# A change to a kernel

A Trainium2 kernel in raw Bass. Each change is traced through the code before it is run; then its result is given, and at the end why.

## The inputs

From the reference program:

~~~python
D_MODEL = 1024
BATCH = 1
SEQ = 512
DEPTH = 4
N_MIXERS = 3
HEAD_DIM = 64
N_HEADS = D_MODEL // HEAD_DIM
Q_BLOCK = 128
NSA_KV_GROUPS = 4
NSA_CMP_LEN = 32
NSA_CMP_STRIDE = 16
NSA_CMP_HIDDEN = 256
NSA_SEL_LEN = 64
NSA_TOP_N = 16
NSA_WINDOW = 512
NSA_IN_DIM = N_HEADS * HEAD_DIM + 6 * NSA_KV_GROUPS * HEAD_DIM + 3 * N_HEADS
SB_IN_DIM = 3 * N_HEADS * HEAD_DIM
SWA_KV_HEADS = 2
SWA_WINDOW = 128
SWA_IN_DIM = (N_HEADS + 2 * SWA_KV_HEADS) * HEAD_DIM
D_FF = 2816
CONV_WIDTH = 3
RMS_EPS = 1e-6
NEG_INF = -1e30
SEL_FORCE = 1e4
N_NSA_LAYERS = (DEPTH + 2) // 3
N_SB_LAYERS = (DEPTH + 1) // 3
N_SWA_LAYERS = DEPTH // 3
kernel_name = "hybrid_nsa_stickbreak_swasink_convffn"
_drawn_inputs = setup_inputs
def setup_inputs(seed: int = 0) -> dict:
    key = jax.random.key(seed)
    ks = jax.random.split(key, 20)
    f32 = jnp.float32
    hd = N_HEADS * HEAD_DIM
    def nrm(k, shape, fan_in):
        return jax.random.normal(k, shape, f32) * fan_in ** -0.5
    return {
        'x': jax.random.normal(ks[0], (BATCH, SEQ, D_MODEL), f32),
        'norm_g': 1.0 + 0.1 * jax.random.normal(ks[1], (DEPTH, 4, D_MODEL), f32),
        'nsa_w_in': nrm(ks[2], (N_NSA_LAYERS, D_MODEL, NSA_IN_DIM), D_MODEL),
        'nsa_cmp_pos': 0.1 * jax.random.normal(ks[3], (N_NSA_LAYERS, 2, NSA_CMP_LEN, HEAD_DIM), f32),
        'nsa_cmp_w1': nrm(ks[4], (N_NSA_LAYERS, 2, NSA_CMP_LEN * HEAD_DIM, NSA_CMP_HIDDEN), NSA_CMP_LEN * HEAD_DIM),
        'nsa_cmp_w2': nrm(ks[5], (N_NSA_LAYERS, 2, NSA_CMP_HIDDEN, HEAD_DIM), NSA_CMP_HIDDEN),
        'nsa_w_out': nrm(ks[6], (N_NSA_LAYERS, hd, D_MODEL), hd),
        'sb_w_in': nrm(ks[7], (N_SB_LAYERS, D_MODEL, SB_IN_DIM), D_MODEL),
        'sb_w_out': nrm(ks[8], (N_SB_LAYERS, hd, D_MODEL), hd),
        'swa_w_in': nrm(ks[9], (N_SWA_LAYERS, D_MODEL, SWA_IN_DIM), D_MODEL),
        'swa_sinks': 0.5 * jax.random.normal(ks[10], (N_SWA_LAYERS, N_HEADS), f32),
        'swa_w_out': nrm(ks[11], (N_SWA_LAYERS, hd, D_MODEL), hd),
        'ffn_w_up': nrm(ks[12], (DEPTH, D_MODEL, 2 * D_FF), D_MODEL),
        'ffn_conv_w': nrm(ks[13], (DEPTH, CONV_WIDTH, 2 * D_FF), CONV_WIDTH),
        'ffn_conv_b': 0.02 * jax.random.normal(ks[14], (DEPTH, 2 * D_FF), f32),
        'ffn_w_down': nrm(ks[15], (DEPTH, D_FF, D_MODEL), D_FF),
    }
def setup_inputs(seed=0):
    import zlib
    import numpy as np
    out = dict(_drawn_inputs(seed))
    spreads = {}
    factors = {}
    for name, (base, spread) in spreads.items():
        noise = np.random.default_rng([zlib.crc32(name.encode()), seed]).standard_normal(out[name].shape)
        drawn = base * np.exp(spread * noise) if base else spread * noise
        out[name] = jnp.asarray(drawn.astype(out[name].dtype))
    for name, factor in factors.items():
        out[name] = (out[name] * factor).astype(out[name].dtype)
    return out
~~~

## The kernel

This version passes the check below. Parts that the changes do not touch are left out, as marked.

~~~python
from contextlib import ExitStack
import numpy as np
import concourse.bass as bass
from concourse import mybir
F32 = mybir.dt.float32
F32R = mybir.dt.float32r
ALU = mybir.AluOpType
ACT = mybir.ActivationFunctionType
AX_X = mybir.AxisListType.X
P = 128
D = 1024
T = 512
DC = D // P
TC = T // P
DEPTH = 4
# ... lines 16 to 20 left out
DFF = 2816
FC = DFF // P
# ... lines 23 to 29 left out
RING = 4
AHEAD = 3
UP_PANELS = FC // 2
# ... lines 33 to 41 left out
MIX_UNITS = {"nsa": 28, "sb": 24, "swa": 10}
class Marks:
    def __init__(self, sem, start=0):
        self.sem, self.n, self.off, self.first = sem, start, None, start
# ... lines 46 to 50 left out
        self.off, self.first, self.per = i * per, self.n, per
# ... lines 52 to 59 left out
        self.kinds = kinds
        self.mix_u, self.out_u, self.up_u, self.down_u = [], [], [], []
        self.mix_p, self.out_p, self.up_p, self.down_p = [], [], [], []
# ... lines 63 to 79 left out
def hybrid_layers(nc, ins, out, kinds=KIND):
    plan = Plan(kinds)
    base0 = (nc.sbuf_base + 63) // 64 * 64
    with ExitStack() as ctx:
        def sem(name):
            return ctx.enter_context(nc.semaphore(name))
        K = 1024
        A_ = 96 * K
        T_ = 184 * K
# ... lines 89 to 99 left out
        xh = fixed("xh", [P, DC, T], F32R)
        xl = fixed("xl", [P, DC, T], F32R)
        w_raw = fixed("w_raw", [P, RING, 1024], F32)
        w_hi = fixed("w_hi", [P, RING, 1024], F32R)
        w_lo = fixed("w_lo", [P, RING, 1024], F32R)
        small = Space(T_, 208 * K - 128)
        ones = small("ones", [P, P], F32)
        norm_g = small("norm_g", [P, DEPTH * 4, DC], F32)
# ... lines 108 to 118 left out
        sq = norm_t("sq", [P, 4, T], F32)
        ss = norm_t("ss", [P, T], F32)
        rn = norm_t("rn", [P, T], F32)
        dh = norm_t("dh", [P, 2, T], F32)
# ... lines 123 to 125 left out
        mix_u = Space(A_, T_)("mix_u", [P, DC, T], F32)
        ffn_u = Space(16 * K, 32 * K)("ffn_u", [P, DC, T], F32)
        psum = ctx.enter_context(nc.psum_tensor("psum", [P, 8, 512], F32))
        consts_landed = sem("consts_landed")
        conv_landed = sem("conv_landed")
        x_landed = [sem(f"x_landed{k}") for k in range(DC // 2)]
        raw_landed = [sem(f"raw_landed{k}") for k in range(RING)]
        hi_done = sem("hi_done")
        split_done = sem("split_done")
        bank_done = sem("bank_done")
        units_done = sem("units_done")
# ... lines 137 to 142 left out
        sq_done = sem("sq_done")
        ss_done = sem("ss_done")
        ssum_done = sem("ssum_done")
        r_done = sem("r_done")
        u_done = sem("u_done")
        dh_done = sem("dh_done")
        h_done = sem("h_done")
        xh_done = sem("xh_done")
        x_ready = sem("x_ready")
        sqh_done = sem("sqh_done")
        ssh_done = sem("ssh_done")
        rsum_done = sem("rsum_done")
        rsum_read = sem("rsum_read")
# ... lines 156 to 170 left out
        def panel_free(pe, p, i=None, step=0):
            if p >= 2:
                pe.wait_ge(evac_v, at(i, step, v_after[p - 1]))
                if s_after[p - 1]:
                    pe.wait_ge(evac_s, s_after[p - 1])
        def bank(p, o):
            return psum[:, 4 * (p % 2) + o, :]
        def load_unit(sp, src, u, i=None):
            if u >= RING or i is not None:
                sp.wait_ge(split_done, at(i, 4, u - RING + 1))
            sp.dma_start(w_raw[:, u % RING, :], src).then_inc(raw_landed[u % RING], 16)
        def load_units(sp, w, first, u0, count, done=0):
# ... lines 183 to 192 left out
        def split_hi(act, u, i=None):
            if u >= plan.units:
                return
            act.wait_ge(raw_landed[u % RING], at(i, 16, 16 * (u // RING + 1)))
            if u >= RING or i is not None:
                act.wait_ge(units_done, at(i, 4, u - RING + 1))
            nc.scalar.activation(w_hi[:, u % RING, :], w_raw[:, u % RING, :], ACT.Copy).then_inc(hi_done, 1)
        def split_lo(dve, u, i=None):
            if u >= plan.units:
                return
            dve.wait_ge(hi_done, at(i, 4, u + 1))
            nc.vector.tensor_tensor(w_lo[:, u % RING, :], w_raw[:, u % RING, :],
                                    w_hi[:, u % RING, :].bitcast(F32), ALU.subtract).then_inc(split_done, 1)
        def split_his(act, u, count):
            count = min(count, plan.units - AHEAD - u)
            turns = count // 4 if count >= 8 else 0
            if turns:
                with act.Fori(0, turns) as i:
                    for k in range(4):
                        split_hi(act, u + k + AHEAD, i)
            for k in range(4 * turns, count):
                split_hi(act, u + k + AHEAD)
        def split_los(dve, u, count):
            count = min(count, plan.units - AHEAD - u)
            turns = count // 4 if count >= 8 else 0
            if turns:
                with dve.Fori(0, turns) as i:
                    for k in range(4):
# ... lines 221 to 241 stand in the diff
                    before(j)
                pe.wait_ge(ready or x_ready, 8 * n + 2 * j + 2)
# ... lines 244 to 250 stand in the diff
            mm = nc.tensor.matmul(bank(p, 3), ones[:], ss[:], start=True, stop=True)
            if by_token:
                for t in range(TC):
                    mm = nc.tensor.matmul(bank(p, 2)[:, t:t + 1], ss[:, t * P:(t + 1) * P], ones[:, 0:1],
                                          start=(t == 0), stop=(t == TC - 1), skip_group_check=True)
            mm.then_inc(rsum_done, 1)
        def act_rb(act, ch, n, p, by_token):
            act.wait_ge(rsum_done, n + 1)
            if by_token:
                act.wait_ge(s_chain, ch.then(nc.scalar.activation(rt[:], bank(p, 2)[:, 0:TC], ACT.Ln, bias=eps[:], scale=1.0 / D)))
                nc.scalar.activation(rt[:], rt[:], ACT.Exp, scale=-0.5)
            a = nc.scalar.activation(rb[:], bank(p, 3), ACT.Ln, bias=eps[:], scale=1.0 / D)
# ... lines 263 to 288 stand in the diff
        def pool_sum_squares(pool, ch, s):
            pool.wait_ge(sq_done, 8 * s + 2)
            m = ch.then(nc.gpsimd.tensor_tensor(ss[:], sq[:, 0, :], sq[:, 1, :], ALU.add))
            pool.wait_ge(sq_done, 8 * s + 3)
            pool.wait_ge(g_chain, m)
            m = ch.then(nc.gpsimd.tensor_tensor(ss[:], ss[:], sq[:, 2, :], ALU.add))
            pool.wait_ge(sq_done, 8 * s + 4)
            pool.wait_ge(g_chain, m)
            nc.gpsimd.tensor_tensor(ss[:], ss[:], sq[:, 3, :], ALU.add).then_inc(ss_done, 1)
        def act_rn(act, ch, s, p):
            act.wait_ge(ssum_done, s + 1)
# ... lines 300 to 344 stand in the diff
            for c in range(2, DC):
                pool.wait_ge(sqh_done, 8 * (s + 1) + c + 1)
                pool.wait_ge(ssh_done, 8 * (s + 1) + c)
# ... lines 348 to 375 stand in the diff
            col = at(i, 4, 2 * p)
            if 0 in steps:
                if i is None or p == 0:
                    act.wait_ge(conv_landed, 32 * (l + 1))
                for q in (0, 1, 2, 3):
                    o = (0, 2, 1, 3)[q]
                    cc = col + (q // 2) + FC * (q % 2)
                    act.wait_ge(xo_done, n4 + (q + 1))
                    nc.scalar.activation(cv[:, o, :], xo[:, o, 2:T + 2], ACT.Identity, bias=conv_b[:, bass.ds(cc, 1)],
                                         scale=conv_w[:, 2, bass.ds(cc, 1)]).then_inc(tap_done, 1)
# ... lines 386 to 389 left out
            if 2 in steps:
                for a in range(2):
                    act.wait_ge(prod_done, n2 + (a + 1))
                    nc.scalar.activation(ah[:, bass.ds(col + a, 1), :], cv[:, 2 + a, :], ACT.Copy).then_inc(ah_done, 1)
        def dve_ffn_panel(dve, ch, l, p, i, steps):
# ... lines 395 to 398 left out
            if 0 in steps:
                dve.wait_ge(units_done, at(i, 8, plan.up_u[l] + 4 * (p + 1)))
                if l or p:
                    dve.wait_ge(conv_done, n4)
                for q in range(4):
# ... lines 404 to 406 left out
                    nc.vector.tensor_tensor(xo[:, o, 2:T + 2], bank(pp, o), rb[:], ALU.mult).then_inc(xo_done, 1)
                dve.wait_ge(xo_done, n4 + 4)
                dve.sem_inc(evac_v, 1)
            for a in range(2):
                if 1 + a in steps:
# ... lines 412 to 417 left out
                    for o, m in zip((a, 2 + a), marks):
                        cc = col + (a + FC * (o // 2))
                        dve.wait_ge(v_chain, m)
                        nc.vector.scalar_tensor_tensor(
                            cv[:, o, :], xo[:, o, 0:T], conv_w[:, 0, bass.ds(cc, 1)], cv[:, o, :], ALU.mult, ALU.add).then_inc(conv_done, 1)
            if 3 in steps:
                for a in range(2):
                    dve.wait_ge(ah_done, n2 + (a + 1))
                    nc.vector.tensor_tensor(al[:, bass.ds(col + a, 1), :], cv[:, 2 + a, :],
                                            ah[:, bass.ds(col + a, 1), :].bitcast(F32), ALU.subtract).then_inc(a_ready, 1)
        def pool_ffn(pool, l):
            with pool.Fori(0, UP_PANELS) as i:
                for a in range(2):
                    pool.wait_ge(silu_done, i * 2 + (2 * UP_PANELS * l + a + 1))
                    pool.wait_ge(conv_done, i * 4 + (4 * UP_PANELS * l + 2 * a + 2))
# ... lines 433 to 439 stand in the diff
            with act.Fori(0, (UP_PANELS - 1) // 2) as i:
                for k in range(2):
                    for j in range(4):
                        c = u0 + 4 * (k + 1) + j + AHEAD
                        split_hi8(act, c, i)
                        act_ffn_panel(act, l, k, i, ((0,), (), (1,), (2,))[j])
            act_ffn_panel(act, l, UP_PANELS - 1, None, (0, 1, 2))
# ... lines 447 to 455 stand in the diff
            nc.scalar.activation(w_hi[:, u % RING, :], w_raw[:, u % RING, :], ACT.Copy).then_inc(hi_done, 1)
        def split_lo8(dve, u, i):
            dve.wait_ge(hi_done, i * 8 + (u + 1))
            nc.vector.tensor_tensor(w_lo[:, u % RING, :], w_raw[:, u % RING, :],
# ... lines 460 to 466 stand in the diff
            z.then_inc(zeros_set, 1)
            dve.wait_ge(zeros_set, l + 1)
            with dve.Fori(0, (UP_PANELS - 1) // 2) as i:
                ch.enter(i, 8)
                for k in range(2):
                    for j in range(4):
                        c = u0 + 4 * (k + 1) + j + AHEAD
                        split_lo8(dve, c, i)
                        dve_ffn_panel(dve, ch, l, k, i, (j,))
            ch.leave((UP_PANELS - 1) // 2)
# ... lines 477 to 485 stand in the diff
        slopes = tail(2048, "slopes", [P, H])
        sinks = tail(2112, "sinks", [P, H])
        mins = tail(2176, "mins", [P, 32])
# ... lines 489 to 614 left out
        o_ready = sem("o_ready")
# ... lines 616 to 625 left out
        def sp_mixer(sp, l, kind):
            u0 = plan.mix_u[l]
            j = sum(x == kind for x in kinds[:l])
            first, w = MIX_UNITS[kind], ins[kind + "_in"]
            load_units(sp, w, first * j, u0, 4, 0 if l else AHEAD)
            if l:
                sp.wait_ge(units_done, plan.mix_u[l])
# ... lines 633 to 649 left out
        def kv_panel(pe, p, us, js=range(4)):
            if 0 in js:
                panel_free(pe, p)
            for j in js:
                u = us[j]
                pe.wait_ge(split_done, u + 1)
                wh = w_hi[:, u % RING, :].rearrange("p (k c) -> p k c", k=2)
                wl = w_lo[:, u % RING, :].rearrange("p (k c) -> p k c", k=2)
# ... lines 658 to 667 left out
                mm.then_inc(units_done, 1)
        def act_k(act, l, b, c0, n_o, rep=1):
            for o in range(n_o):
                act.wait_ge(kt_done, kc_before[l] + c0 + o + 1)
                for a in range(2):
                    g = 2 * o + a
                    src = ktmp[64 * a:64 * a + 64, b, o, :].unsqueeze(1).to_broadcast([64, rep, T])
                    for e in (a, 1 - a):
                        nc.scalar.activation(kh[b][64 * e:64 * e + 64, g * rep:(g + 1) * rep, :], src, ACT.Copy).then_inc(kh_done, 1)
        def dve_k_low(dve, ch, l, b, c0, n_o, rep=1):
            for o in range(n_o):
                dve.wait_ge(kh_done, 4 * (kc_before[l] + c0 + o + 1))
# ... lines 680 to 693 left out
        def dve_q(dve, ch, l, half, p, u_end, scale, dst):
            dve.wait_ge(units_done, u_end)
# ... lines 696 to 701 left out
        def dve_k(dve, ch, l, b, p, u_end, n_o):
            dve.wait_ge(units_done, u_end)
            for o in range(n_o):
                nc.vector.tensor_tensor(ktmp[:, b, o, :], bank(p, o), rb[:], ALU.mult).then_inc(kt_done, 1)
        def act_v(act, ch, b, p, u_end):
            act.wait_ge(units_done, u_end)
# ... lines 708 to 726 left out
        def pe_attention(pe, l, kind):
# ... lines 728 to 743 left out
            def turn(it, more):
# ... lines 745 to 775 left out
        def dve_attention(dve, ch, l, kind):
# ... lines 777 to 779 left out
            def queries(it, r):
# ... lines 781 to 783 left out
                nc.vector.tensor_tensor(qs[d_, r % 2, :], qt[s_, bass.ds(it * 2 + r // 2, 1), :],
                                        qs[s_, r % 2, :].bitcast(F32), ALU.subtract).then_inc(qs_ready, 1)
            def biased(it, s):
# ... lines 787 to 797 left out
                x = nc.vector.tensor_tensor_reduce(out=sp_[:, s % 4, 0:nk * P], in0=psum[:, s % 4, 0:nk * P], in1=bias,
                                                   scale=1.0, scalar=3e38, op0=ALU.add, op1=ALU.min,
# ... lines 800 to 809 left out
            def turn(it, more):
                def output(job, steps):
# ... lines 812 to 827 left out
                    if 3 in steps:
# ... lines 829 to 832 left out
                        if kind == "nsa":
                            dve.wait_ge(oa_done, it * (n // 4) + (OM_FREE + oa0 + job - 1))
                            nc.vector.tensor_tensor(om[:, job % 2, :, :], bk, bc, ALU.mult).then_inc(om_done, 1)
                        else:
                            nc.vector.tensor_tensor(ot[:, :, bass.ds((it * R + r) * DH, DH)], bk, bc, ALU.mult).then_inc(om_done, 1)
# ... lines 838 to 876 left out
        def act_attention(act, l, kind):
# ... lines 878 to 881 left out
            def queries(it, r):
# ... lines 883 to 886 left out
                nc.scalar.activation(qs[s_, r % 2, :], qt[s_, bass.ds(it * 2 + r // 2, 1), :], ACT.Copy).then_inc(qh_done, 1)
            def turn(it, more):
# ... lines 889 to 902 left out
                def copy(s):
# ... lines 904 to 906 left out
                    nc.scalar.activation(pt[:, 1, 0:nk * P], psum[:, 5, 0:nk * P], ACT.Copy).then_inc(pts_done, 1)
# ... lines 908 to 922 left out
        def pool_attention(pool, l, kind):
# ... lines 924 to 927 left out
            def table(it, r):
# ... lines 929 to 931 left out
                nc.gpsimd.tensor_tensor(tb[:, r % 2, 0:w], dist[:, 0:w],
                                        slopes[:, bass.ds(it * R + r, 1)].to_broadcast([P, w]), ALU.mult).then_inc(tb_done, 1)
            def turn(it, more):
                def add(job):
# ... lines 936 to 941 left out
                    nc.gpsimd.tensor_tensor(dst, dst, om[:, job % 2, :, :], ALU.add).then_inc(oa_done, 1)
# ... lines 943 to 953 left out
        def pe_turn_o(pe, l, src, p, cs):
            for c in cs:
                if c >= 4:
                    pe.wait_ge(o_ready, 8 * l + c - 3)
# ... lines 958 to 960 left out
        def act_turn_o(act, l, p):
            for c in range(DC):
                act.wait_ge(ott_done, 8 * l + c + 1)
                nc.scalar.activation(xh[:, c, :], bank(p + 1, c % 4), ACT.Copy).then_inc(oh_done, 1)
        def dve_turn_o(dve, l, p):
            for c in range(DC):
                dve.wait_ge(oh_done, 8 * l + c + 1)
                nc.vector.tensor_tensor(xl[:, c, :], bank(p + 1, c % 4), xh[:, c, :].bitcast(F32), ALU.subtract).then_inc(o_ready, 1)
        def pe_out(pe, l, src):
            p, u = plan.out_p[l], plan.out_u[l]
            def turn_next(j):
                if j in (1, 2):
# ... lines 973 to 998 stand in the diff
            panel_free(pe, A)
            pe.wait_ge(gw_ready, k + 1)
            for c in range(DC):
                mm = three(bank(A, 3)[0:48, :], gwh[:, c, :], gwl[:, c, :], xh[:, c, :], xl[:, c, :], c == 0, c == DC - 1)
            mm.then_inc(gate_sum, 1)
            def hidden(j):
# ... lines 1005 to 1007 left out
                pe.wait_ge(split_done, u + 1)
                for q in range(4):
                    m, cols = 4 * (j % 4) + q, slice(CMP_HID * q, CMP_HID * (q + 1))
                    mm = three(bank(A, c)[0:NX, 0:CMP_HID], xch[c][:, m, :, :].rearrange("p g n -> p (g n)"),
                               xcl[c][:, m, :, :].rearrange("p g n -> p (g n)"), w_hi[:, u % RING, cols], w_lo[:, u % RING, cols],
                               m == 0, m == 15)
                mm.then_inc(units_done, 1)
# ... lines 1015 to 1077 left out
            pe.wait_ge(v_ready, kvs_before[l] + 2)
            pe_attention(pe, l, "nsa")
            pe.wait_ge(oa_done, OM_FREE + oa_before[l] + 2 * H)
            pe_out(pe, l, ot)
# ... lines 1082 to 1088 stand in the diff
            split_his(act, u0 + 4, 8)
            split_hi(act, u0 + 12 + AHEAD)
            for c in range(2):
                act.wait_ge(xcf_done, 2 * k + c + 1)
                nc.scalar.activation(xch[c][:], xcf[c][:], ACT.Copy).then_inc(xch_done, 1)
            split_his(act, u0 + 13, 3)
            act_k(act, l, 0, 0, 2)
            act_v(act, ch, 0, p0 + 3, u0 + 16)
            split_his(act, u0 + 16, 4)
# ... lines 1098 to 1103 left out
            act.wait_ge(units_done, u0 + 26)
# ... lines 1105 to 1111 left out
            for half in range(2):
                act.wait_ge(ca_done, 2 * k + half + 1)
                v = sp_[:, 2 * half:2 * half + 2, :]
                nc.scalar.activation(v, v, ACT.Exp, scale=-1.0).then_inc(ce_done, 1)
            act_k(act, l, 1, 2, 2)
            act_v(act, ch, 1, p0 + 5, u0 + 28)
            for i in range(TC):
                act.wait_ge(co_done, TC * k + i + 1)
                for q in range(2):
                    m = ch.then(nc.scalar.activation(ot[:, i, 512 * q:512 * q + 512], bank(p0 + 5 - i % 2, q), ACT.Copy))
                act.wait_ge(s_chain, m)
                act.sem_inc(co_ready, 1)
            act.wait_ge(k_ready, kc_before[l] + 4)
            act_attention(act, l, "nsa")
            act_turn_o(act, l, plan.out_p[l])
# ... lines 1127 to 1133 stand in the diff
            split_lo(dve, u0 + 4 + AHEAD)
            dve_q(dve, ch, l, 0, p0, u0 + 4, -SCALE, qt)
            split_los(dve, u0 + 5, 4)
            dve_q(dve, ch, l, 1, p0 + 1, u0 + 8, -SCALE, qt)
            split_los(dve, u0 + 9, 4)
            dve.wait_ge(units_done, u0 + 12)
# ... lines 1140 to 1158 left out
            for c in range(2):
                dve.wait_ge(xch_done, 2 * k + c + 1)
                nc.vector.tensor_tensor(xcl[c][:], xcf[c][:], xch[c][:].bitcast(F32), ALU.subtract).then_inc(xc_ready, 1)
# ... lines 1162 to 1166 left out
            nc.vector.tensor_tensor(glog[:], bank(p0 + 4, 3)[0:48, :], rb[0:48, :], ALU.mult).then_inc(glog_done, 1)
# ... lines 1168 to 1202 left out
            for half in range(2):
# ... lines 1204 to 1209 left out
                nc.vector.tensor_tensor(v, v, spread(0, half), ALU.subtract).then_inc(ca_done, 1)
# ... lines 1211 to 1213 left out
            for half in range(2):
                v = rows(half)
                dve.wait_ge(ce_done, 2 * k + half + 1)
                dve.wait_ge(v_chain, ch.then(nc.vector.tensor_reduce(stat(0, half), v, AX_X, ALU.add)))
                dve.wait_ge(v_chain, ch.then(nc.vector.tensor_scalar(stat(0, half), stat(0, half), 1e-30, None, ALU.max)))
                dve.wait_ge(v_chain, ch.then(nc.vector.reciprocal(stat(1, half), stat(0, half))))
                dve.wait_ge(v_chain, ch.then(nc.vector.tensor_tensor(stat(3, half), stat(1, half), stat(2, half), ALU.mult)))
                nc.vector.tensor_tensor(v, v, spread(3, half), ALU.mult).then_inc(cp_ready, 1)
# ... lines 1222 to 1233 left out
        def pool_nsa(pool, l):
# ... lines 1235 to 1238 left out
            pool.wait_ge(units_done, plan.mix_u[l] + 26)
# ... lines 1240 to 1246 left out
        def pe_swa(pe, l):
            n, u0, p0 = 2 * l, plan.mix_u[l], plan.mix_p[l]
            panel_free(pe, p0)
            for j in range(2):
                u = u0 + j
                pe.wait_ge(split_done, u + 1)
                for q in range(4):
                    c = 4 * j + q
                    if q % 2 == 0:
                        pe.wait_ge(x_ready, 8 * n + c + 2)
                    wk, wv = slice(256 * q, 256 * q + P), slice(256 * q + P, 256 * q + 2 * P)
                    three(bank(p0, 0), w_hi[:, u % RING, wk], w_lo[:, u % RING, wk], xh[:, c, :], xl[:, c, :], c == 0, c == DC - 1)
                    for t in range(TC):
                        tok = slice(t * P, (t + 1) * P)
                        mm = three(bank(p0, 2)[:, tok], xh[:, c, tok], xl[:, c, tok], w_hi[:, u % RING, wv],
# ... lines 1262 to 1269 stand in the diff
            pe.wait_ge(v_ready, kvs_before[l] + 1)
            pe_attention(pe, l, "swa")
# ... lines 1272 to 1278 stand in the diff
            for t in range(TC):
                for g in range(SG):
                    src = bank(p0, 2)[:, t * P + g * DH:t * P + (g + 1) * DH]
                    m = ch.then(nc.scalar.activation(vt[0][:, t, g * P:(g + 1) * P].rearrange("p (e d) -> p e d", d=DH),
                                                     src.unsqueeze(1).to_broadcast([P, 2, DH]), ACT.Copy, scale=rt[:, t:t + 1]))
# ... lines 1284 to 1286 left out
            split_his(act, u0 + 3, 7)
            act.wait_ge(k_ready, kc_before[l] + 1)
            act.wait_ge(q_done, qn_before[l] + 2)
            act.wait_ge(mix_landed, 16 * small_before[l])
            act_attention(act, l, "swa")
            act_turn_o(act, l, plan.out_p[l])
# ... lines 1293 to 1299 stand in the diff
            dve.wait_ge(kt_done, kc_before[l] + 1)
            dve.sem_inc(evac_v, 1)
            dve_k_low(dve, ch, l, 0, 0, 1, 2)
            split_los(dve, u0 + 3, 3)
            dve_q(dve, ch, l, 0, p0 + 1, u0 + 6, -SCALE, qt)
            split_los(dve, u0 + 6, 4)
            dve_q(dve, ch, l, 1, p0 + 2, u0 + 10, -SCALE, qt)
            dve.wait_ge(mix_landed, 16 * small_before[l])
            dve.wait_ge(v_chain, ch.then(nc.vector.tensor_scalar(neg_sinks[:], sinks[:], -1.0, None, ALU.mult)))
            dve_attention(dve, ch, l, "swa")
            dve_turn_o(dve, l, plan.out_p[l])
# ... lines 1311 to 1314 left out
            pool_attention(pool, l, "swa")
        OFF = {0: 0, 1: 512, 3: 896, 2: 1024}
        HT = 8
        def sb_banks(e):
# ... lines 1319 to 1328 stand in the diff
                for j in range(4):
                    u = u0 + 4 * k + j
                    pe.wait_ge(split_done, u + 1)
                    for q in range(2):
                        c = 2 * j + q
                        w_ = slice(512 * q, 512 * q + 512)
                        for t in range(TC):
                            tok = slice(t * P, (t + 1) * P)
                            mm = three(bank(p0 + k, t), xh[:, c, tok], xl[:, c, tok], w_hi[:, u % RING, w_], w_lo[:, u % RING, w_],
                                       c == 0, c == DC - 1)
                    mm.then_inc(units_done, 1)
            panel_free(pe, p0 + 7)
# ... lines 1341 to 1390 left out
                        scores(e + 2)
                values(HT - 1)
                pe.wait_ge(so_done, it * HT + HT)
# ... lines 1394 to 1400 stand in the diff
                act.wait_ge(units_done, u0 + 20 + 4 * half)
                for t in range(TC):
                    m = ch.then(nc.scalar.activation(sv_t[:, t, 512 * half:512 * half + 512], bank(p0 + 4 + half, t), ACT.Copy,
                                                     scale=rt[:, t:t + 1]))
# ... lines 1405 to 1407 left out
                if half == 0:
                    split_his(act, u0 + 21, 3)
            with act.Fori(0, H // HT) as it:
                ch.enter(it, 2 * HT)
                def logs(e):
# ... lines 1413 to 1417 left out
                    act.wait_ge(s_chain, ch.then(nc.scalar.activation(b, b, ACT.Exp, scale=-1.0)))
# ... lines 1419 to 1429 left out
                act.wait_ge(so_done, it * HT + HT)
            ch.leave(H // HT)
            act_turn_o(act, l, plan.out_p[l])
# ... lines 1433 to 1439 stand in the diff
                dve_q(dve, ch, l, k % 2, p0 + k, u0 + 4 * k + 4, SCALE if k < 2 else 1.0, sq_t if k < 2 else sk_t)
                for j in range(5, 8):
                    split_lo(dve, u0 + 4 * k + j + AHEAD)
            split_los(dve, u0 + 20, 4)
# ... lines 1444 to 1449 left out
            with dve.Fori(0, H // HT) as it:
                def sticks(e):
# ... lines 1452 to 1454 left out
                    nc.vector.scalar_tensor_tensor(sb_sp[:, e % 2, :], sb_banks(e), 0.0, sb_l[:, e % 2, :], ALU.max, ALU.add).then_inc(spm_done, 1)
# ... lines 1456 to 1463 left out
                    nc.vector.tensor_tensor(later[:, 2, :], part(1, 3), later[:, 0, :], ALU.add).then_inc(later_done, 1)
                def output(e):
# ... lines 1466 to 1504 left out
        def _(sp):
            sp.dma_start(norm_g[:], ins["norm_g"]).then_inc(consts_landed, 16)
            sp.dma_start(ident[:], ins["ident"]).then_inc(consts_landed, 16)
            for k in range(DC // 2):
                sp.dma_start(h[:, 2 * k:2 * k + 2, :], ins["x"][:, 2 * k:2 * k + 2, :]).then_inc(x_landed[k], 16)
                if k < AHEAD:
                    load_unit(sp, ins[kinds[0] + "_in" if kinds[0] else "w_up"][k], k)
            for l, kind in enumerate(kinds):
                if l:
                    sp.wait_ge(conv_done, 4 * UP_PANELS * l)
# ... lines 1515 to 1520 left out
            last = per * len(kinds) - 1
            for c in range(DC):
                sp.wait_ge(h_done, 8 * last + c + 1)
                sp.dma_start(out[:, c, :], h[:, c, :]).then_inc(out_landed, 16)
            sp.wait_ge(out_landed, 16 * DC)
# ... lines 1526 to 1534 left out
        def _(act):
# ... lines 1536 to 1540 left out
            for l, kind in enumerate(kinds):
                last = l == len(kinds) - 1
# ... lines 1543 to 1552 left out
        def _(dve):
# ... lines 1554 to 1556 left out
            nc.vector.memset(ones[:], 1.0).then_inc(ones_set, 1)
            dve_update(dve, -1, None, None, 0)
            for l, kind in enumerate(kinds):
                last = l == len(kinds) - 1
# ... lines 1561 to 1567 left out
        def _(pool):
# ... lines 1569 to 1571 left out
            for l, kind in enumerate(kinds):
                last = l == len(kinds) - 1
# ... lines 1574 to 1635 left out
def kernel(**inputs):
# ... lines 1637 to 1642 left out
    ins = {k: nc.dram_tensor(k, v.shape, mybir.dt.from_np(v.dtype), kind="ExternalInput").ap() for k, v in arrays.items()}
# ... lines 1644 to 1648 left out
~~~

## The check

Each version is built for the chip and then run in the instruction-level simulator with its race detector on. The run must end, and the outputs must be finite and agree with the reference within bounds. A version can fail by a data race, a semaphore race, a deadlock, NaN or inf, wrong values, a read of memory that it has not written, or a refusal by the build. The simulator fills memory that was never written with NaN and refuses most reads of bytes that still belong to an earlier tile. The race detector takes semaphore waits and drains, with what follows from them, as order. Queue order serves between TensorE's matmuls and transposes, except in the row-tile case below; on another engine it does not order a compute instruction's write after an earlier compute instruction's read, whatever the distance. It also counts as data races, when nothing orders them, two engines on one PSUM bank and 32-partition quadrant, reads included; two matmuls from different row tiles of one tiling mode into one bank and quadrant; and two Pool instructions in which different Q7 cores both read or both write the same 16 partitions, the cores being counted from each operand's start partition. A wait on an engine's compute instruction covers its earlier compute instructions. Most reads of SBUF or PSUM bytes last written under another tensor's name are refused, padding included.

## Change 1, to the kernel above

~~~diff
--- before.py
+++ after.py
@@ -221,21 +221,59 @@
                         split_lo(dve, u + k + AHEAD, i)
             for k in range(4 * turns, count):
                 split_lo(dve, u + k + AHEAD)
-        def unit_products(pe, p, u, xhi, xlo, first, last, i=None):
+        def unit_products(pe, p, u, xhi, xlo, first, last, i=None, between=None):
             pe.wait_ge(split_done, at(i, 4, u + 1))
-            unit_matmuls(p, u, xhi, xlo, first, last, last)
-        def unit_matmuls(p, u, xhi, xlo, first, last, by_bank):
+            unit_matmuls(p, u, xhi, xlo, first, last, last, between)
+        def unit_matmuls(p, u, xhi, xlo, first, last, by_bank, between=None):
             wh = w_hi[:, u % RING, :].rearrange("p (k o c) -> p k o c", k=2, c=P)
             wl = w_lo[:, u % RING, :].rearrange("p (k o c) -> p k o c", k=2, c=P)
             order = [(k, o) for o in range(4) for k in range(2)] if by_bank else [(k, o) for k in range(2) for o in range(4)]
             for k, o in order:
+                if between and k == 0:
+                    between(o)
                 nc.tensor.matmul(bank(p, o), wh[:, k, o, :], xhi(k), start=(first and k == 0), stop=False)
                 nc.tensor.matmul(bank(p, o), wl[:, k, o, :], xhi(k), start=False, stop=False)
                 mm = nc.tensor.matmul(bank(p, o), wh[:, k, o, :], xlo(k), start=False, stop=(last and k == 1))
                 if by_bank and k == 1 and o < 3:
                     mm.then_inc(bank_done, 1)
             mm.then_inc(units_done, 1)
-        def x_panel(pe, p, u0, n, i=None, step=0, turn=4, ready=None, output=False, before=None):
+        def first_panel(pe, p, u0, n):
+            panel_free(pe, p)
+            for j in range(4):
+                u = u0 + j
+                wh = w_hi[:, u % RING, :].rearrange("p (k o c) -> p k o c", k=2, c=P)
+                wl = w_lo[:, u % RING, :].rearrange("p (k o c) -> p k o c", k=2, c=P)
+                for k in range(2):
+                    c = 2 * j + k
+                    pe.wait_ge(xh_done, 8 * n + c + 1)
+                    pe.wait_ge(split_done, u + 1)
+                    for o in range(4):
+                        nc.tensor.matmul(bank(p, o), wh[:, k, o, :], xh[:, c, :], start=(c == 0), stop=False)
+                        nc.tensor.matmul(bank(p, o), wl[:, k, o, :], xh[:, c, :], start=False, stop=False)
+                    pe.wait_ge(x_ready, 8 * n + c + 1)
+                    for o in range(4):
+                        mm = nc.tensor.matmul(bank(p, o), wh[:, k, o, :], xl[:, c, :], start=False, stop=(c == DC - 1))
+                mm.then_inc(units_done, 1)
+        def after_rsum(pe, p, u0, n, by_token):
+            panel_free(pe, p)
+            def sums_taken(o):
+                if o == (2 if by_token else 3):
+                    pe.wait_ge(rsum_read, n + 1)
+            for j in range(4):
+                pe.wait_ge(split_done, u0 + j + 1)
+                unit_matmuls(p, u0 + j, lambda k: xh[:, 2 * j + k, :], lambda k: xl[:, 2 * j + k, :], j == 0, j == 3,
+                             False) if j else first_by_bank(p, u0, sums_taken)
+        def first_by_bank(p, u, before):
+            wh = w_hi[:, u % RING, :].rearrange("p (k o c) -> p k o c", k=2, c=P)
+            wl = w_lo[:, u % RING, :].rearrange("p (k o c) -> p k o c", k=2, c=P)
+            for o in range(4):
+                before(o)
+                for k in range(2):
+                    nc.tensor.matmul(bank(p, o), wh[:, k, o, :], xh[:, k, :], start=(k == 0), stop=False)
+                    nc.tensor.matmul(bank(p, o), wl[:, k, o, :], xh[:, k, :], start=False, stop=False)
+                    mm = nc.tensor.matmul(bank(p, o), wh[:, k, o, :], xl[:, k, :], start=False, stop=False)
+            mm.then_inc(units_done, 1)
+        def x_panel(pe, p, u0, n, i=None, step=0, turn=4, ready=None, output=False, before=None, between=None):
             panel_free(pe, p, i, step)
             for j in range(4):
                 if before:
@@ -244,7 +282,7 @@
                 pe_u = u0 + j
                 pe.wait_ge(split_done, at(i, turn, pe_u + 1))
                 unit_matmuls(p, pe_u, lambda k: xh[:, 2 * j + k, :], lambda k: xl[:, 2 * j + k, :], j == 0, j == 3,
-                             output and j == 3)
+                             output and j == 3, between if j == 3 else None)
         def pe_rsum(pe, n, p, by_token):
             pe.wait_ge(ssh_done, 8 * (n + 1))
             panel_free(pe, p)
@@ -263,26 +301,28 @@
             a.then_inc(rsum_read, 1)
             act.wait_ge(rsum_read, n + 1)
             nc.scalar.activation(rb[:], rb[:], ACT.Exp, scale=-0.5).then_inc(rb_done, 1)
-        def pe_post(pe, s, p):
-            panel_free(pe, p + 1)
-            pe.wait_ge(ss_done, s + 1)
-            nc.tensor.matmul(bank(p + 1, 3), ones[:], ss[:], start=True, stop=False)
-            for o in range(4):
-                pe.wait_ge(sq_done, 8 * s + 5 + o)
-                mm = nc.tensor.matmul(bank(p + 1, 3), ones[:], sq[:, o, :], start=False, stop=(o == 3))
-            mm.then_inc(ssum_done, 1)
-        def act_squares(act, s, half, u):
+        def pe_post(pe, s, p, o):
+            if o == 2:
+                panel_free(pe, p + 1)
+                pe.wait_ge(ss_done, s + 1)
+                nc.tensor.matmul(bank(p + 1, 3), ones[:], ss[:], start=True, stop=False)
+            for c in ((), (), (0,), (1,), (2, 3))[o]:
+                pe.wait_ge(sq_done, 8 * s + 5 + c)
+                mm = nc.tensor.matmul(bank(p + 1, 3), ones[:], sq[:, c, :], start=False, stop=(c == 3))
+            if o == 4:
+                mm.then_inc(ssum_done, 1)
+        def act_squares(act, s, half, p, u_end):
             if half:
                 act.wait_ge(ss_done, s + 1)
             for o in range(4):
-                act.wait_ge(u_done, 8 * s + 4 * half + o + 1)
-                nc.scalar.activation(sq[:, o, :], u[:, 4 * half + o, :], ACT.Square).then_inc(sq_done, 1)
-        def dve_take_u(dve, s, p, half, u_end, u):
+                if o < 3:
+                    act.wait_ge(bank_done, 6 * s + 3 * half + o + 1)
+                else:
+                    act.wait_ge(units_done, u_end)
+                nc.scalar.activation(sq[:, o, :], bank(p, o), ACT.Square).then_inc(sq_done, 1)
+        def dve_take_u(dve, s, p, half, u):
             for o in range(4):
-                if o < 3:
-                    dve.wait_ge(bank_done, 6 * s + 3 * half + o + 1)
-                else:
-                    dve.wait_ge(units_done, u_end)
+                dve.wait_ge(sq_done, 8 * s + 4 * half + o + 1)
                 nc.vector.tensor_copy(u[:, 4 * half + o, :], bank(p, o)).then_inc(u_done, 1)
             dve.wait_ge(u_done, 8 * s + 4 * half + 4)
             dve.sem_inc(evac_v, 1)
@@ -300,45 +340,45 @@
             act.wait_ge(s_chain, ch.then(nc.scalar.activation(rn[:], bank(p + 1, 3), ACT.Ln, bias=eps[:], scale=1.0 / D)))
             nc.scalar.activation(rn[:], rn[:], ACT.Exp, scale=-0.5).then_inc(r_done, 1)
         def dve_update(dve, s, u, g_post, g_pre):
-            if u is not None:
-                dve.wait_ge(r_done, s + 1)
-            for c0 in range(0, DC, 2):
-                if u is not None:
-                    for c in (c0, c0 + 1):
-                        if c >= 2:
-                            dve.wait_ge(h_done, 8 * s + c - 1)
-                        nc.vector.scalar_tensor_tensor(dh[:, c % 2, :], u[:, c, :], norm_g[:, g_post, c:c + 1],
-                                                       rn[:], ALU.mult, ALU.mult).then_inc(dh_done, 1)
-                    for c in (c0, c0 + 1):
-                        dve.wait_ge(dh_done, 8 * s + c + 1)
-                        nc.vector.tensor_tensor(h[:, c, :], h[:, c, :], dh[:, c % 2, :], ALU.add).then_inc(h_done, 1)
-                if g_pre is not None:
-                    for c in (c0, c0 + 1):
-                        dve.wait_ge(xh_done, 8 * (s + 1) + c + 1)
-                        if s < 0:
-                            dve.wait_ge(x_landed[c // 2], 16)
-                        else:
-                            dve.wait_ge(h_done, 8 * s + c + 1)
-                        nc.vector.scalar_tensor_tensor(xl[:, c, :], h[:, c, :], norm_g[:, g_pre, c:c + 1],
-                                                       xh[:, c, :].bitcast(F32), ALU.mult, ALU.subtract).then_inc(x_ready, 1)
-                if s < 0 and c0 // 2 < AHEAD:
-                    split_lo(dve, c0 // 2)
+            def low(c):
+                dve.wait_ge(xh_done, 8 * (s + 1) + c + 1)
+                nc.vector.scalar_tensor_tensor(xl[:, c, :], h[:, c, :], norm_g[:, g_pre, c:c + 1],
+                                               xh[:, c, :].bitcast(F32), ALU.mult, ALU.subtract).then_inc(x_ready, 1)
+            if u is None:
+                for c in range(DC):
+                    dve.wait_ge(x_landed[c // 2], 16)
+                    low(c)
+                    if c % 2:
+                        split_lo(dve, c // 2)
+                return
+            dve.wait_ge(r_done, s + 1)
+            for c in range(DC):
+                if c >= 2:
+                    dve.wait_ge(h_done, 8 * s + c - 1)
+                nc.vector.scalar_tensor_tensor(dh[:, c % 2, :], u[:, c, :], norm_g[:, g_post, c:c + 1],
+                                               rn[:], ALU.mult, ALU.mult).then_inc(dh_done, 1)
+                if c and g_pre is not None:
+                    dve.wait_ge(h_done, 8 * s + c)
+                    low(c - 1)
+                dve.wait_ge(dh_done, 8 * s + c + 1)
+                nc.vector.tensor_tensor(h[:, c, :], h[:, c, :], dh[:, c % 2, :], ALU.add).then_inc(h_done, 1)
+            if g_pre is not None:
+                dve.wait_ge(h_done, 8 * s + DC)
+                low(DC - 1)
         def act_update(act, s, g_pre, first_units=False):
-            for c0 in range(0, DC, 2):
+            for c in range(DC):
                 if s < 0:
-                    act.wait_ge(x_landed[c0 // 2], 16)
-                for c in (c0, c0 + 1):
-                    if s >= 0:
-                        act.wait_ge(h_done, 8 * s + c + 1)
-                    nc.scalar.activation(xh[:, c, :], h[:, c, :], ACT.Copy, scale=norm_g[:, g_pre, c:c + 1]).then_inc(xh_done, 1)
-                for c in (c0, c0 + 1):
-                    if c >= 4:
-                        act.wait_ge(ssh_done, 8 * (s + 1) + c - 3)
-                    elif s >= 0:
-                        act.wait_ge(ssum_done, s + 1)
-                    nc.scalar.activation(sq[:, c % 4, :], h[:, c, :], ACT.Square).then_inc(sqh_done, 1)
-                if first_units and c0 // 2 < AHEAD:
-                    split_hi(act, c0 // 2)
+                    act.wait_ge(x_landed[c // 2], 16)
+                else:
+                    act.wait_ge(h_done, 8 * s + c + 1)
+                nc.scalar.activation(xh[:, c, :], h[:, c, :], ACT.Copy, scale=norm_g[:, g_pre, c:c + 1]).then_inc(xh_done, 1)
+                if c >= 4:
+                    act.wait_ge(ssh_done, 8 * (s + 1) + c - 3)
+                elif s >= 0:
+                    act.wait_ge(ssum_done, s + 1)
+                nc.scalar.activation(sq[:, c % 4, :], h[:, c, :], ACT.Square).then_inc(sqh_done, 1)
+                if first_units and c % 2:
+                    split_hi(act, c // 2)
         def pool_h_squares(pool, s):
             pool.wait_ge(sqh_done, 8 * (s + 1) + 2)
             nc.gpsimd.tensor_tensor(ss[:], sq[:, 0, :], sq[:, 1, :], ALU.add).then_inc(ssh_done, 2)
@@ -348,28 +388,31 @@
                 nc.gpsimd.tensor_tensor(ss[:], ss[:], sq[:, c % 4, :], ALU.add).then_inc(ssh_done, 1)
         def pe_ffn(pe, l, n):
             u0, p0 = plan.up_u[l], plan.up_p[l]
-            x_panel(pe, p0, u0, n)
+            first_panel(pe, p0, u0, n)
             pe_rsum(pe, n, p0 + 1, False)
-            pe.wait_ge(rsum_read, n + 1)
-            with pe.Fori(0, (UP_PANELS - 1) // 2) as i:
+            after_rsum(pe, p0 + 1, u0 + 4, n, False)
+            x_panel(pe, p0 + 2, u0 + 8, n)
+            with pe.Fori(0, (UP_PANELS - 3) // 2) as i:
                 for k in range(2):
-                    x_panel(pe, p0 + 1 + k, u0 + 4 + 4 * k, n, i, 2, 8)
+                    x_panel(pe, p0 + 3 + k, u0 + 12 + 4 * k, n, i, 2, 8)
             for half in range(2):
                 d0, p = plan.down_u[l] + FC // 2 * half, plan.down_p[l] + half
+                s = 2 * l + 1 if kinds[0] else l
                 panel_free(pe, p)
                 turns = (FC // 2 - 2) // 4
                 def down_unit(k, i=None):
                     pe.wait_ge(a_ready, at(i, 8, FC * l + 2 * k + 2))
                     off = (lambda q: 2 * k + q) if i is None else (lambda q: 8 * i + (2 * k + q))
                     unit_products(pe, p, d0 + k, lambda q: ah[:, off(q), :], lambda q: al[:, off(q), :],
-                                  k == 0, k == FC // 2 - 1, i)
+                                  k == 0, k == FC // 2 - 1, i,
+                                  (lambda o: pe_post(pe, s, p, o)) if half and k == FC // 2 - 1 else None)
                 down_unit(0)
                 with pe.Fori(0, turns) as i:
                     for k in range(1, 5):
                         down_unit(k, i)
                 for k in range(1 + 4 * turns, FC // 2):
                     down_unit(k)
-            pe_post(pe, 2 * l + 1 if kinds[0] else l, plan.down_p[l] + 1)
+            pe_post(pe, s, p, 4)
         def act_ffn_panel(act, l, p, i, steps):
             n4 = at(i, 8, 4 * (UP_PANELS * l + p))
             n2 = at(i, 4, 2 * (UP_PANELS * l + p))
@@ -433,7 +476,7 @@
                     nc.gpsimd.tensor_tensor(cv[:, 2 + a, :], cv[:, a, :], cv[:, 2 + a, :], ALU.mult).then_inc(prod_done, 1)
         def act_ffn(act, ch, l, n, s):
             u0 = plan.up_u[l]
-            split_his(act, u0, 4)
+            split_his(act, u0 + 1, 3)
             act_rb(act, ch, n, plan.up_p[l] + 1, False)
             act.wait_ge(rb_done, n + 1)
             nc.scalar.preload_act_table(ACT.Silu)
@@ -447,9 +490,10 @@
             nc.scalar.preload_act_table_set(LN_EXP)
             d0 = plan.down_u[l]
             split_his(act, d0, FC // 2 + 2)
-            act_squares(act, s, 0, ffn_u)
+            act_squares(act, s, 0, plan.down_p[l], d0 + FC // 2)
             split_his(act, d0 + FC // 2 + 2, FC // 2 - 2)
-            act_squares(act, s, 1, ffn_u)
+            act_squares(act, s, 1, plan.down_p[l] + 1, d0 + FC)
+            split_hi(act, d0 + FC + AHEAD)
         def split_hi8(act, u, i):
             act.wait_ge(raw_landed[u % RING], i * 32 + 16 * (u // RING + 1))
             act.wait_ge(units_done, i * 8 + (u - RING + 1))
@@ -460,7 +504,7 @@
                                     w_hi[:, u % RING, :].bitcast(F32), ALU.subtract).then_inc(split_done, 1)
         def dve_ffn(dve, ch, l, n, s):
             u0 = plan.up_u[l]
-            split_los(dve, u0, 4)
+            split_los(dve, u0 + 1, 3)
             dve.wait_ge(rb_done, n + 1)
             for o in range(4):
                 z = nc.vector.memset(xo[:, o, 0:2], 0.0)
@@ -477,9 +521,10 @@
             dve_ffn_panel(dve, ch, l, UP_PANELS - 1, None, (0, 1, 2, 3))
             d0 = plan.down_u[l]
             split_los(dve, d0, FC // 2 + 2)
-            dve_take_u(dve, s, plan.down_p[l], 0, d0 + FC // 2, ffn_u)
+            dve_take_u(dve, s, plan.down_p[l], 0, ffn_u)
             split_los(dve, d0 + FC // 2 + 2, FC // 2 - 2)
-            dve_take_u(dve, s, plan.down_p[l] + 1, 1, d0 + FC, ffn_u)
+            dve_take_u(dve, s, plan.down_p[l] + 1, 1, ffn_u)
+            split_lo(dve, d0 + FC + AHEAD)
         def tail(off, name, shape, dt=F32):
             return Space(t_start + 16 * K + 256 + 512 + off, small.end)(name, shape, dt)
         dist = tail(0, "dist", [P, T])
@@ -973,26 +1018,27 @@
                     pe_turn_o(pe, l, src, p, (2 * j + 2, 2 * j + 3))
             pe_turn_o(pe, l, src, p, range(4))
             x_panel(pe, p, u, l, ready=o_ready, output=True, before=turn_next)
-            x_panel(pe, p + 1, u + 4, l, ready=o_ready, output=True)
-            pe_post(pe, 2 * l, p + 1)
+            x_panel(pe, p + 1, u + 4, l, ready=o_ready, output=True, between=lambda o: pe_post(pe, 2 * l, p + 1, o))
+            pe_post(pe, 2 * l, p + 1, 4)
         def act_out(act, l):
             u = plan.out_u[l]
             split_his(act, u, 6)
-            act_squares(act, 2 * l, 0, mix_u)
+            act_squares(act, 2 * l, 0, plan.out_p[l], u + 4)
             split_his(act, u + 6, 2)
-            act_squares(act, 2 * l, 1, mix_u)
+            act_squares(act, 2 * l, 1, plan.out_p[l] + 1, u + 8)
+            split_hi(act, u + 8 + AHEAD)
         def dve_out(dve, l):
             u = plan.out_u[l]
             split_los(dve, u, 6)
-            dve_take_u(dve, 2 * l, plan.out_p[l], 0, u + 4, mix_u)
+            dve_take_u(dve, 2 * l, plan.out_p[l], 0, mix_u)
             split_los(dve, u + 6, 2)
-            dve_take_u(dve, 2 * l, plan.out_p[l] + 1, 1, u + 8, mix_u)
+            dve_take_u(dve, 2 * l, plan.out_p[l] + 1, 1, mix_u)
+            split_lo(dve, u + 8 + AHEAD)
         def pe_nsa(pe, l):
             k, n, u0, p0 = nsa_before[l], 2 * l, plan.mix_u[l], plan.mix_p[l]
-            x_panel(pe, p0, u0, n)
+            first_panel(pe, p0, u0, n)
             pe_rsum(pe, n, p0 + 1, True)
-            pe.wait_ge(rsum_read, n + 1)
-            x_panel(pe, p0 + 1, u0 + 4, n)
+            after_rsum(pe, p0 + 1, u0 + 4, n, True)
             x_panel(pe, p0 + 2, u0 + 8, n)
             kv_panel(pe, p0 + 3, [u0 + 12 + j for j in range(4)])
             A = p0 + 4
@@ -1082,7 +1128,7 @@
         qn_before = [sum({"nsa": 2, "sb": 4, "swa": 2}.get(x, 0) for x in kinds[:l]) for l in range(len(kinds))]
         def act_nsa(act, ch, l):
             k, n, u0, p0 = nsa_before[l], 2 * l, plan.mix_u[l], plan.mix_p[l]
-            split_his(act, u0, 4)
+            split_his(act, u0 + 1, 3)
             act_rb(act, ch, n, p0 + 1, True)
             act.wait_ge(mix_landed, 16 * small_before[l])
             nc.scalar.activation(gwh[:], gw[:], ACT.Copy).then_inc(gw_hi, 1)
@@ -1127,7 +1173,7 @@
             act_out(act, l)
         def dve_nsa(dve, ch, l):
             k, n, u0, p0 = nsa_before[l], 2 * l, plan.mix_u[l], plan.mix_p[l]
-            split_los(dve, u0, 4)
+            split_los(dve, u0 + 1, 3)
             dve.wait_ge(gw_hi, k + 1)
             nc.vector.tensor_tensor(gwl[:], gw[:], gwh[:].bitcast(F32), ALU.subtract).then_inc(gw_ready, 1)
             dve.wait_ge(rb_done, n + 1)
@@ -1262,8 +1308,7 @@
                                    w_lo[:, u % RING, wv], c == 0 and t == 0, c == DC - 1, skip_group_check=True)
                 mm.then_inc(units_done, 1)
             pe_rsum(pe, n, p0 + 1, True)
-            pe.wait_ge(rsum_read, n + 1)
-            x_panel(pe, p0 + 1, u0 + 2, n)
+            after_rsum(pe, p0 + 1, u0 + 2, n, True)
             x_panel(pe, p0 + 2, u0 + 6, n)
             panel_free(pe, p0 + 4)
             pe.wait_ge(k_ready, kc_before[l] + 1)
@@ -1272,7 +1317,7 @@
             pe_out(pe, l, ot)
         def act_swa(act, ch, l):
             n, u0, p0 = 2 * l, plan.mix_u[l], plan.mix_p[l]
-            split_his(act, u0, 2)
+            split_his(act, u0 + 1, 1)
             act_rb(act, ch, n, p0 + 1, True)
             split_hi(act, u0 + 2 + AHEAD)
             act_k(act, l, 0, 0, 1, 2)
@@ -1293,7 +1338,7 @@
             act_out(act, l)
         def dve_swa(dve, ch, l):
             n, u0, p0 = 2 * l, plan.mix_u[l], plan.mix_p[l]
-            split_los(dve, u0, 2)
+            split_los(dve, u0 + 1, 1)
             dve.wait_ge(rb_done, n + 1)
             split_lo(dve, u0 + 2 + AHEAD)
             dve_k(dve, ch, l, 0, p0, u0 + 2, 1)
@@ -1319,10 +1364,10 @@
             return psum[:].rearrange("p b n -> p (b n)")[:, 1536 * (e % 2):1536 * (e % 2) + NT]
         def pe_sb(pe, l):
             n, u0, p0 = 2 * l, plan.mix_u[l], plan.mix_p[l]
-            x_panel(pe, p0, u0, n)
+            first_panel(pe, p0, u0, n)
             pe_rsum(pe, n, p0 + 1, True)
-            pe.wait_ge(rsum_read, n + 1)
-            for k in range(1, 4):
+            after_rsum(pe, p0 + 1, u0 + 4, n, True)
+            for k in range(2, 4):
                 x_panel(pe, p0 + k, u0 + 4 * k, n)
             for k in range(4, 6):
                 panel_free(pe, p0 + k)
@@ -1394,7 +1439,7 @@
             pe_out(pe, l, so_t)
         def act_sb(act, ch, l):
             n, u0, p0 = 2 * l, plan.mix_u[l], plan.mix_p[l]
-            split_his(act, u0, 4)
+            split_his(act, u0 + 1, 3)
             act_rb(act, ch, n, p0 + 1, True)
             split_his(act, u0 + 4, 17)
             for half in range(2):
@@ -1433,7 +1478,7 @@
             act_out(act, l)
         def dve_sb(dve, ch, l):
             n, u0, p0 = 2 * l, plan.mix_u[l], plan.mix_p[l]
-            split_los(dve, u0, 4)
+            split_los(dve, u0 + 1, 3)
             dve.wait_ge(rb_done, n + 1)
             for k in range(4):
                 split_lo(dve, u0 + 4 * k + 4 + AHEAD)
~~~

### Trace

1. The diff in order.
 - `unit_matmuls` and `unit_products` gain a `between(o)` hook. `first_panel`, `after_rsum` and `first_by_bank` are new. `x_panel` passes the hook at j == 3.
 - `pe_post` is cut into steps o = 2, 3, 4. `act_squares` reads PSUM, and `dve_take_u` waits on `sq_done`.
 - `dve_update` and `act_update` go chunk by chunk; the initial splits cover 4 units.
 - `pe_ffn`: panels 0, 1 and 2 stand outside the loop, which shrinks.
 - Each section splits from `u0 + 1`, and the section before it splits one unit more.
 - The nsa, swa and sb mixers call the new helpers.

2. Is every unit split once and in order? After an out section at u, `split_his` covers u+3..u+10, and the new `split_hi(act, u + 8 + AHEAD)` covers u+11, which is next u0+3. The next section then runs `split_his(act, u0 + 1, 3)`: u0+4, u0+5, u0+6. The old code gave u0+3..u0+6. SWA with count 1 gives u0+4, then `split_hi(act, u0 + 2 + AHEAD)` gives u0+5. In down, 13 + 9 = 22 units reach d0+24, and the extra one is d0+25. At the end of the plan d0+25 meets `u >= plan.units` and returns. DVE mirrors each. At the start, c = 1, 3, 5, 7 split units 0..3; the first mixer begins at 4 = 0+1+AHEAD. Numbering closes.

3. Can the extra split hang? Unit 3 has no load in the prologue (`k < AHEAD`), but `sp_mixer` calls `load_units(..., u0, 4, 0 if l else AHEAD)`, and slot 3 needs no earlier split. For later layers the same call loads u0..u0+3 before `sp.wait_ge(units_done, plan.mix_u[l])`. The u0+3 load waits for split u0, done earlier. `split_hi` at u0+3 waits for `units_done` u0, which `act_squares` half 1 has already awaited. The up-weight loading lines are left out. No printed cycle exists.

4. Does the PE stall on its own new hook? In the last unit of half 1 the order is bank-major. Bank 0 increments `bank_done` to 6s+4, bank 1 to 6s+5. At o = 2 the PE waits for `ss_done` s+1, which depends on half 0 squares, then `sq_done` 8s+5, which needs bank 0: already issued. At o = 3 it waits 8s+6, needing bank 1. At o = 4, after `units_done`, it waits 8s+7 and 8s+8. ACT has its 9 down splits before half 1; the last, d0+24, waits `units_done` d0+21, reached before the last unit. No cycle.

5. Does `panel_free(pe, p + 1)` in the hook wait for the still unfinished panel p? The building of `v_after` is left out, but the passing FFN settles its meaning. `pe_rsum` calls `panel_free(p0+1)`, while panel p0 is evacuated only after `rb_done`, which follows `rsum_done`. If `v_after[p0]` included panel p0, the passing kernel would hang. It therefore counts panels below p0, and the hook needs only half 0 evacuated. DVE does that after half 0's `sq_done`. Closed.

6. PSUM sharing in evacuation: ACT squares bank(p,o) after `bank_done` or `units_done`; DVE copies the same bank only after `sq_done` 8s+4half+o+1, while ACT may be at bank o+1. These are distinct banks. `evac_v` follows DVE's copies, which follow ACT's reads, so the later PE write is ordered after both. The hook writes bank(p+1,3), of opposite parity, freed by that same `evac_v`.

7. Is `sq` reused too early now that ACT no longer waits for `u_done`? For half 0 the former reader is Pool's h-squares chain; PE waited for `ssh_done` 8(n+1) in `pe_rsum`, and the `bank_done` wait inherits it. Attention temporaries that may share those bytes are used by DVE; the out panel waited for `o_ready`, incremented after `dve_attention`, and NSA also waits for `oa_done`. For half 1, `ss_done` s+1 covers Pool's reads. The update's `sq` writes for c < 4 wait for `ssum_done`; c >= 4 wait for `ssh_done` c-3.

8. DVE update by hand. c = 0: dh slot 0, wait dh, add, `h_done` 8s+1. c = 1: dh slot 1, then wait `h_done` 8s+1 and `low(0)`, which waits `xh_done` 8(s+1)+1, available once ACT sees `h_done` 8s+1. c = 2: wait `h_done` 8s+1 before dh slot 0, so add 0 has completed. c = 7: waits 8s+6 for slot 1 (add 5), does `low(6)`, adds, then after the loop waits 8s+8 and does `low(7)`. ACT at c = 6 waits `ssh_done` 3, from Pool's add of slot 2; Pool needs `sqh_done` only up to 3. No cycle.

9. `ffn_u` sits at 16 K to 32 K, perhaps over `xh`; the `fixed` base lines are left out. If so, ACT writes `xh[c]` only after add c, which follows the `u[:, c]` read through `dh_done`. Later chunks of `u` remain untouched until their own add. This alias is harmless.

10. `first_panel` now starts on `xh_done`, before `x_ready`. It writes bank(p0,3), which `pe_post` filled and `act_rn` reads. ACT's `xh` copies need `h_done`, after `r_done`, after the final rn instruction; `xh_done` 8n+1 thus covers the Ln read. The low products wait for `x_ready` 8n+c+1. start is set only at c = 0, for each bank; stop comes at c = 7.

11. `after_rsum`: by token, banks 2 and 3 hold sums; the wait `rsum_read` n+1 stands before o = 2. ACT reads bank 2 for `rt`, awaits it, then reads bank 3 with the increment. Without tokens only bank 3 matters, and o = 3 waits. Banks 0 and 1 are free by `panel_free`. Later units come after that. `first_by_bank` uses chunks 0 and 1, and x is complete because each mixer's first panel waited through `x_ready` 8n+8, SWA included.

12. FFN loop counts: 11 panels; 0, 1, 2 outside, then (11-3)//2 = 4 turns of 2 give 3..10. Units start at u0+12, and slots and parity repeat under steps 8 and 2. The middle turn i = 2, k = 1 is panel 8 at u0+32, as 12+4+16. SB uses panels 2 and 3 at u0+8 and u0+12; the earlier k = 1 panel is `after_rsum`.

13. Types and interleaving: ScalarE may read fp32 PSUM and write `sq` in SBUF. The post group occupies its own bank, so, as the Trainium skill's PSUM page states, its start clears only that bank's written-bits. Tuple indices 2, 3, 4 yield (0,), (1,), (2, 3); stop falls on c = 3, and `ssum_done` increments once.

14. Weighing: no fault followed from a printed line. The riskiest access is the early PE write to bank(p0,3) after `act_rn`, closed by `pe.wait_ge(xh_done, 8 * n + c + 1)`. Some loader lines remain unseen. The forecast is that the version passes.

Verdict before the run: it passes the check (chance of passing: 86 in 100).

### Result

The version passed the check. It also gave the right result on a Trainium2 chip.

## Why change 1 passed

A near version failed with a data race:

~~~text
PsumBankConflict: PSUM bank conflict (core 0): DVE READ(psum) and the earlier Activation READ(psum) both use PSUM bank 0, partitions 0-31, and nothing orders them: the earlier instruction is Activation instruction #317 and engine DVE is only synchronized with Activation instructions through #316.
Prior Instruction I-12811 : ACT Activation wait:S[bank_done]>=1 out=[dt.float32@sq_65_set:[[2048, 128], [1, 512]]] in=[dt.float32@psum_set:[[4096, 128], [1, 512]], 0, 1, 0] func=ActivationFunctionType.Square  update:S[sq_done]++1
[cut]
~~~

From that version to this one:

~~~diff
--- before.py
+++ after.py
@@ -321,10 +321,7 @@
                     act.wait_ge(units_done, u_end)
                 nc.scalar.activation(sq[:, o, :], bank(p, o), ACT.Square).then_inc(sq_done, 1)
-        def dve_take_u(dve, s, p, half, u_end, u):
+        def dve_take_u(dve, s, p, half, u):
             for o in range(4):
-                if o < 3:
-                    dve.wait_ge(bank_done, 6 * s + 3 * half + o + 1)
-                else:
-                    dve.wait_ge(units_done, u_end)
+                dve.wait_ge(sq_done, 8 * s + 4 * half + o + 1)
                 nc.vector.tensor_copy(u[:, 4 * half + o, :], bank(p, o)).then_inc(u_done, 1)
             dve.wait_ge(u_done, 8 * s + 4 * half + 4)
@@ -525,7 +522,7 @@
             d0 = plan.down_u[l]
             split_los(dve, d0, FC // 2 + 2)
-            dve_take_u(dve, s, plan.down_p[l], 0, d0 + FC // 2, ffn_u)
+            dve_take_u(dve, s, plan.down_p[l], 0, ffn_u)
             split_los(dve, d0 + FC // 2 + 2, FC // 2 - 2)
-            dve_take_u(dve, s, plan.down_p[l] + 1, 1, d0 + FC, ffn_u)
+            dve_take_u(dve, s, plan.down_p[l] + 1, 1, ffn_u)
             split_lo(dve, d0 + FC + AHEAD)
         def tail(off, name, shape, dt=F32):
@@ -1034,7 +1031,7 @@
             u = plan.out_u[l]
             split_los(dve, u, 6)
-            dve_take_u(dve, 2 * l, plan.out_p[l], 0, u + 4, mix_u)
+            dve_take_u(dve, 2 * l, plan.out_p[l], 0, mix_u)
             split_los(dve, u + 6, 2)
-            dve_take_u(dve, 2 * l, plan.out_p[l] + 1, 1, u + 8, mix_u)
+            dve_take_u(dve, 2 * l, plan.out_p[l] + 1, 1, mix_u)
             split_lo(dve, u + 8 + AHEAD)
         def pe_nsa(pe, l):
~~~

The riskiest edit moves the squares from SBUF to PSUM. `act_squares` now reads `bank(p, o)`, the same bank that `dve_take_u` copies. In the kernel before the change ACT read `u` after `u_done`, so only DVE read that bank.

The near version let both engines start on `bank_done`. Its message names a DVE read and the ACT Square, instruction #317, on bank 0, partitions 0-31, with DVE synchronized only through #316. The Square waits `S[bank_done]>=1`, which is s = 0, half 0, o = 0, and it increments `sq_done`.

This version removes DVE's `bank_done` and `units_done` waits and puts in `dve.wait_ge(sq_done, 8 * s + 4 * half + o + 1)`. For that bank it is `sq_done` 1, the Square's own increment. ACT may then be on bank o + 1, a different bank. `evac_v` follows the copies, so it also puts ACT's reads before PE's reuse of the panel.

The deciding rule, that two reads by two engines in one bank and quadrant need order, comes from the check and the message. The PSUM page of the Trainium skill states that such colliding reads are an error on trn2 as well.

The trace in hindsight. The forecast was right. Step 6 decided it: "DVE copies the same bank only after `sq_done` 8s+4half+o+1", which recounts to 1 for the bank in the message. The closing step named the early write to bank(p0,3) as riskiest; the near version broke at step 6's place instead.

Step 3 rested partly on left-out loader lines, step 5 inferred the meaning of `v_after`, step 7 guessed at attention temporaries sharing bytes with `sq`, and step 9 guessed the place of `xh`. The passing run settles that none of these gave a race or a hang in the simulator, and the chip run gave the right result.

To carry over. When a second engine is made to read a PSUM bank directly instead of the SBUF copy, check that one engine's read waits on the other's completion for each bank; a shared wait on the TensorE producer leaves the two reads unordered.
